# Transformer block with S5, pooling and memory-attention branches, gating and FFN

A Trainium2 kernel in Tile, and a series of changes to it. Each change is traced through the code, then its result is given.

The kernel processes four query tiles of 512 columns, the second with eight extra sample columns, through a normalisation, three branches, gates, an output projection and a feed-forward network. Every fp32 operand of a large matmul is split into a rounded `hi` and a remainder `lo`, and three products accumulate in PSUM. Weights stream through `wr`, `wh` and `wl` slots in the fixed order of `_SEQ`, four ahead. Generators such as `s5_first`, `norm_stats` and `finish` wait in the list `background`, and `step` and `flush` place their parts between foreground instructions. Tracked reads and writes of each tile order the engines, and a tile's slot is freed when all its accesses are done.

## The inputs

The reference program's inputs, by name, type and shape:

~~~text
x_prompt: float32 [1, 2048, 1024]
x_sample: float32 [8, 1, 1024]
mem_prompt: float32 [1, 256, 1024]
cache_mem_k: float32 [1, 8, 256, 4, 128]
cache_mem_v: float32 [1, 8, 256, 4, 128]
state_ssm_re: float32 [1, 8, 32, 64]
state_ssm_im: float32 [1, 8, 32, 64]
state_pool: float32 [1, 8, 15, 512]
g_mix_pre: float32 [1, 1024]
g_mix_post: float32 [1, 1024]
g_ffn_pre: float32 [1, 1024]
g_ffn_post: float32 [1, 1024]
g_mem: float32 [1, 1024]
w_in: float32 [1, 1024, 4608]
w_kv: float32 [1, 1024, 1024]
ssm_lam_re: float32 [1, 32, 64]
ssm_lam_im: float32 [1, 32, 64]
ssm_log_dt: float32 [1, 32]
ssm_b_re: float32 [1, 32, 64, 16]
ssm_b_im: float32 [1, 32, 64, 16]
ssm_c_re: float32 [1, 32, 16, 64]
ssm_c_im: float32 [1, 32, 16, 64]
ssm_d: float32 [1, 512]
ssm_w_glu: float32 [1, 512, 512]
ssm_b_glu: float32 [1, 512]
pool_w: float32 [1, 4, 128, 128]
pool_scale: float32 [1, 512]
w_branch_up: float32 [1, 3, 512, 1024]
w_out: float32 [1, 1024, 1024]
w_ffn_in: float32 [1, 1024, 5632]
w_ffn_out: float32 [1, 2816, 1024]
~~~

## The kernel

This version passes the check below. Parts that the changes do not touch are left out, as marked.

~~~python
import math
from contextlib import ExitStack
import numpy as np
import concourse.bass as bass
import concourse.bacc as bacc
import concourse.tile as tile
from concourse import mybir
from concourse.bass_utils import run_bass_kernel_spmd
from concourse.masks import make_identity
F32 = mybir.dt.float32
F32R = mybir.dt.float32r
I32 = mybir.dt.int32
AF = mybir.ActivationFunctionType
ALU = mybir.AluOpType
AX = mybir.AxisListType.X
MUL, ADD, SUB = ALU.mult, ALU.add, ALU.subtract
P = 128
SEQ = 2048
DM = 1024
KD = DM // P
TQ = 512
NQ = SEQ // TQ
NCK = TQ // 4
NS = 8
QS = 1
BW = 512
NB = BW // P
DFF = 2816
NF = DFF // P
FCH = (6, 6, 5, 5)
FOFF = (0, 6, 12, 17)
NMEM = 256
NH = 4
W520 = TQ + NS
EPS = 1e-6
SCALE = P ** -0.5
GELU_K = 2.0 * math.sqrt(2.0 / math.pi)
MAGIC = 1.5 * 2.0 ** 23
TC_ARGS = {"schedule_with_timeline_sim": True}
AHEAD = 4
STEPS = (2, 3, 1, 1)
ON_POOL = ("us", "gl", "uq")
ORDER = ((1, 2, 0), (0, 1, 2), (0, 1, 2), (0, 1, 2))
def _weight_plan():
    us = [("us", i) for i in range(4)]
    glu = [("gl", i) for i in range(2)]
    proj = [("uq", 0), ("uq", 1), ("KT",), ("V",), ("uq", 2), ("uq", 3)]
    proj += [("up", m) for m in range(NB)] + [("pw",)]
    def gates(b):
        r = []
        for j in range(KD):
            if j % 2 == 0:
                r.append(("ub", b, j // 2))
            r.append(("gt", b, j))
        return r
    wo = [("wo", m) for m in range(KD)]
    ffn = []
    for c in range(len(FCH)):
        for f in range(FOFF[c], FOFF[c] + FCH[c]):
            ffn += [("fa", f), ("fb", f)]
        if c > 0:
            ffn += [("fo", c - 1, m) for m in range(KD)]
    ffn += [("fo", len(FCH) - 1, m) for m in range(KD)]
    seq = [("wk", h) for h in range(NH)] + [("wv", i) for i in range(4)] + us
    for q in range(NQ):
        if q > 0:
            seq += glu
        seq += proj
        for b in ORDER[q]:
            if q == 0 and b == 0:
                seq += glu
            seq += gates(b)
        seq += wo
        if q + 1 < NQ:
            seq += us
        seq += ffn
    return seq
_SEQ = _weight_plan()
_STORED = [k for k in dict.fromkeys(_SEQ) if k[0] not in ("KT", "V")]
_WIDX = {k: i for i, k in enumerate(_STORED)}
def _ncols(key):
    if key[0] == "pw":
        return NB * P
    if key[0] == "fo":
        return FCH[key[1]] * P
    return KD * P
def trunk(ctx, tc, nc, I, O):
    V, S, G, T = nc.vector, nc.scalar, nc.gpsimd, nc.tensor
    pool = ctx.enter_context(tc.tile_pool(name="sb", bufs=1))
    psp = ctx.enter_context(tc.tile_pool(name="ps", bufs=1, space=bass.MemoryType.PSUM))
    drp = ctx.enter_context(tc.tile_pool(name="dr", bufs=1, space=bass.MemoryType.DRAM))
    uid = [0]
    BUFS = {"h": 16, "br": 24, "acc": 8, "xr": 3, "U": 7, "G": 2, "PT": 4, "tmp": 7, "rb": 1, "rb2": 1,
            "ops": 4, "wr": 2, "wh": 4, "wl": 4}
    SIZE = {"tmp": 528, "ops": 512, "G": 512, "wr": 1024, "wh": 1024, "wl": 1024}
    def nm(tag):
        uid[0] += 1
        return f"{tag}_{uid[0]}"
    def slot(tag, dt=F32):
        n = nm(tag)
        return pool.tile([P, SIZE.get(tag, W520)], dt, tag=tag, name=n, bufs=BUFS[tag])
    def small(shape, tag, bufs=1, dt=F32):
        n = nm(tag)
        return pool.tile(shape, dt, tag=tag, name=n, bufs=bufs)
    def psum():
        n = nm("pa")
        return psp.tile([P, 512], F32, tag="pa", name=n, bufs=6)
    def psum2():
        n = nm("pb")
        return psp.tile([P, 512], F32, tag="pb", name=n, bufs=2)
    def dram(shape, name):
        return drp.tile(shape, F32, tag=name, name=name, bufs=1)
    def f(ap):
        return ap.bitcast(F32)
    def split(dst_hi, dst_lo, src, eng=None):
        S.activation(dst_hi, src, AF.Copy)
        (eng or V).tensor_tensor(dst_lo, src, f(dst_hi), SUB)
    def blocks(q):
        return [(0, 256), (256, 264)] if q == QS else [(0, 512)]
    def width(q):
        return W520 if q == QS else TQ
    ident = small([P, P], "ident")
    make_identity(nc, ident)
    ones = small([P, P], "ones")
    V.memset(ones, 1.0)
    gv = small([P, 5, KD], "gv")
    nc.sync.dma_start(gv, I["gvec"])
    g_pre, g_post, g_fpre, g_fpost, g_mem = (gv[:, i, :] for i in range(5))
    cv = small([P, 2, NB], "cv")
    nc.sync.dma_start(cv, I["cvec"])
# ... lines 131 to 145 left out
    background = []
    def step(n=1):
        while n > 0 and background:
            try:
                next(background[0])
                n -= 1
            except StopIteration:
                background.pop(0)
    def flush():
        step(1 << 30)
    seq = _SEQ
    wstate = {"emit": 0, "cur": 0, "buf": {}}
    def w_emit(i):
        key = seq[i]
        n = _ncols(key)
        raw = slot("wr")
        if key[0] == "KT":
            src = d_kt
        elif key[0] == "V":
            src = d_v
        else:
            src = I["w_all"][_WIDX[key]]
        nc.sync.dma_start(raw[:, :n], src[:, :n])
        hi, lo = slot("wh", F32R), slot("wl", F32R)
        split(hi[:, :n], lo[:, :n], raw[:, :n], G if key[0] in ON_POOL else V)
        wstate["buf"][i] = (hi, lo)
    def wget(*key):
        i = wstate["cur"]
        assert seq[i] == key, (seq[i], key)
        while wstate["emit"] <= min(i + AHEAD, len(seq) - 1):
            w_emit(wstate["emit"])
            wstate["emit"] += 1
        wstate["cur"] += 1
        return wstate["buf"].pop(i)
    def mm3(out, wh, wl, rh, rl, start, stop):
        T.matmul(out, lhsT=wh, rhs=rh, start=start, stop=False)
        T.matmul(out, lhsT=wh, rhs=rl, start=False, stop=False)
        T.matmul(out, lhsT=wl, rhs=rh, start=False, stop=stop)
    def mmk(q, ps, w, act, off=0, first=True, last=True):
        hi, lo = w
        nk = len(act)
        bl = blocks(q)
        for k in range(nk):
            sl = slice(off + k * P, off + (k + 1) * P)
            st, sp = first and k == 0, last and k == nk - 1
            ah, al = act[k]
            for p_, (o, n) in zip(ps, bl):
                T.matmul(p_[:, :n], lhsT=hi[:, sl], rhs=ah[:, o:o + n], start=st, stop=False)
                T.matmul(p_[:, :n], lhsT=hi[:, sl], rhs=al[:, o:o + n], start=False, stop=False)
            for p_, (o, n) in zip(ps, bl):
                T.matmul(p_[:, :n], lhsT=lo[:, sl], rhs=ah[:, o:o + n], start=False, stop=sp)
    def pst(q):
        return [psum() for _ in blocks(q)]
    def each(q, ps):
        return [(p_[:, :n], slice(o, o + n)) for p_, (o, n) in zip(ps, blocks(q))]
    def rsqrt_core(d, v, n):
        a = slot("tmp")[:, :n]
        V.tensor_scalar(d.bitcast(I32), v.bitcast(I32), -0.5, float(0x5F3759DF), MUL, ADD)
        V.tensor_scalar(v, v, -0.5, None, MUL)
        for _ in range(3):
            V.tensor_tensor(a, d, d, MUL)
            V.tensor_tensor(a, a, v, MUL)
            V.scalar_tensor_tensor(d, a, 1.5, d, ADD, MUL)
    def rsqrt_mean(dst, sums, bl):
        for o, n in bl:
            ps = psum2()
            T.matmul(ps[:, :n], lhsT=ones, rhs=sums[:, o:o + n], start=True, stop=True)
            v = slot("tmp")[:, :n]
            V.tensor_scalar(v, ps[:, :n], 1.0 / DM, EPS, MUL, ADD)
            rsqrt_core(dst[:, o:o + n], v, n)
    def rsqrt_scaled(dst, sums, r, bl):
        for o, n in bl:
            ps = psum2()
            T.matmul(ps[:, :n], lhsT=ones, rhs=sums[:, o:o + n], start=True, stop=True)
            v = slot("tmp")[:, :n]
            d = dst[:, o:o + n]
            rr = r[:, o:o + n]
            V.tensor_tensor(v, rr, ps[:, :n], MUL)
# ... lines 224 to 227 left out
    def load_x(q, k):
        t = slot("xr")
        nc.sync.dma_start(t[:, :TQ], I["x_t"][q, :, k, :])
        if q == QS:
            nc.sync.dma_start(t[:, TQ:], I["xs_t"][:, k, :])
        return t
    def norm_first(h):
        xs = [slot("br") for _ in range(KD)]
        for k in range(KD):
            nc.sync.dma_start(xs[k][:, :TQ], I["x_t"][0, :, k, :])
        st = slot("tmp")
        for k in range(KD):
            sq = st if k == 0 else slot("tmp")
            S.activation(sq[:, :TQ], xs[k][:, :TQ], AF.Square)
            if k > 0:
                V.tensor_tensor(st[:, :TQ], st[:, :TQ], sq[:, :TQ], ADD)
        yield
        rb = slot("rb2")
        rsqrt_mean(rb, st, [(0, TQ)])
        for k in range(KD):
            t = xs[k][:, :TQ]
            V.scalar_tensor_tensor(t, t, g_pre[:, k:k + 1], rb[:, :TQ], MUL, MUL)
            hi, lo = slot("h", F32R), slot("h", F32R)
            split(hi[:, :TQ], lo[:, :TQ], t)
            h.append((hi, lo))
    def norm_stats(q):
        n = width(q)
        st = slot("tmp")
        for k in range(KD):
            xt = load_x(q, k)
            if k == 0:
                S.activation(st[:, :n], xt[:, :n], AF.Square)
            else:
                sq = slot("tmp")
                S.activation(sq[:, :n], xt[:, :n], AF.Square)
                G.tensor_tensor(st[:, :n], st[:, :n], sq[:, :n], ADD)
            if k % 2:
                yield
        rb = slot("rb")
        rsqrt_mean(rb, st, blocks(q))
        nc.sync.dma_start(d_rb[q, :, :n], rb[:, :n])
        yield
    def norm_apply(q, h):
        n = width(q)
        rb = slot("rb")
        nc.sync.dma_start(rb[:, :n], d_rb[q, :, :n])
        for k in range(KD):
            xt = load_x(q, k)
            t = slot("tmp")
            V.scalar_tensor_tensor(t[:, :n], xt[:, :n], g_pre[:, k:k + 1], rb[:, :n], MUL, MUL)
            hi, lo = slot("h", F32R), slot("h", F32R)
            split(hi[:, :n], lo[:, :n], t[:, :n])
            h.append((hi, lo))
            yield
    def mem_kv(first):
        mt = [slot("br") for _ in range(4)]
        for i in range(4):
            nc.sync.dma_start(mt[i][:, :512], I["mem_t"][:, i, :])
        st, sq = slot("tmp"), slot("tmp")
        S.activation(st[:, :512], mt[0][:, :512], AF.Square)
        for i in range(1, 4):
            sq = slot("tmp")
            S.activation(sq[:, :512], mt[i][:, :512], AF.Square)
            V.tensor_tensor(st[:, :512], st[:, :512], sq[:, :512], ADD)
        V.tensor_tensor(st[:, :256], st[:, :256], st[:, 256:512], ADD)
        rb = slot("rb")
        rsqrt_mean(rb, st, [(0, NMEM)])
        mh, ml = [], []
        for i in range(4):
            hi, lo = slot("br", F32R), slot("br", F32R)
            t = slot("tmp")
            for j in range(2):
                sl = slice(j * NMEM, (j + 1) * NMEM)
                V.scalar_tensor_tensor(t[:, sl], mt[i][:, sl], g_mem[:, 2 * i + j:2 * i + j + 1], rb[:, :NMEM], MUL, MUL)
            split(hi[:, :512], lo[:, :512], t[:, :512])
            for j in range(2):
                sl = slice(j * NMEM, (j + 1) * NMEM)
                mh.append(hi[:, sl])
                ml.append(lo[:, sl])
        next(first)
        for hh in range(NH):
            wh, wl = wget("wk", hh)
            ps = psum()
            for k in range(KD):
                sl = slice(k * P, (k + 1) * P)
                mm3(ps[:, :NMEM], wh[:, sl], wl[:, sl], mh[k], ml[k], k == 0, k == KD - 1)
            t = slot("tmp")
            S.activation(t[:, :NMEM], ps[:, :NMEM], AF.Copy)
            nc.sync.dma_start(d_kt[:, hh * NMEM:(hh + 1) * NMEM], t[:, :NMEM])
            nc.sync.dma_start(O["mk"][:, hh, :], t[:, :NMEM])
        pv = [psum() for _ in range(2)]
        for i in range(4):
            wh, wl = wget("wv", i)
            for kk in range(2):
                k = 2 * i + kk
                sl = slice(kk * BW, (kk + 1) * BW)
                for m in range(2):
                    ms = slice(m * P, (m + 1) * P)
                    T.matmul(pv[m], lhsT=mh[k][:, ms], rhs=wh[:, sl], start=k == 0, stop=False)
                    T.matmul(pv[m], lhsT=mh[k][:, ms], rhs=wl[:, sl], start=False, stop=False)
                    T.matmul(pv[m], lhsT=ml[k][:, ms], rhs=wh[:, sl], start=False, stop=k == KD - 1)
        for m in range(2):
            t = slot("tmp")
            S.activation(t[:, :BW], pv[m], AF.Copy)
            nc.sync.dma_start(d_v[:, m * BW:(m + 1) * BW], t[:, :BW])
            nc.sync.dma_start(O["mv"][:, m, :], t[:, :BW])
    def exp_precise(dst, src, n):
        k, r, p = (slot("tmp")[:, :n] for _ in range(3))
        V.tensor_scalar(k, src, 1.0 / math.log(2.0), MAGIC, MUL, ADD)
        V.tensor_scalar(k, k, -MAGIC, None, ADD)
        V.tensor_scalar(k, k, -126.0, 127.0, ALU.max, ALU.min)
        V.scalar_tensor_tensor(r, k, -0.693359375, src, MUL, ADD)
        V.scalar_tensor_tensor(r, k, 2.12194440e-4, r, MUL, ADD)
        V.tensor_scalar(p, r, 1.0 / 5040.0, None, MUL)
        for c in (1.0 / 720, 1.0 / 120, 1.0 / 24, 1.0 / 6, 0.5, 1.0):
            V.scalar_tensor_tensor(p, p, c, r, ADD, MUL)
        V.tensor_scalar(k.bitcast(I32), k, float(2 ** 23), float(127 * 2 ** 23), MUL, ADD)
        V.scalar_tensor_tensor(dst, p, 1.0, k, ADD, MUL)
    def sincos(sn, cs, th, n):
        k, h2, p = (slot("tmp")[:, :n] for _ in range(3))
        V.tensor_scalar(k, th, 1.0 / (2.0 * math.pi), MAGIC, MUL, ADD)
        V.tensor_scalar(k, k, -MAGIC, None, ADD)
        rest = 2.0 * math.pi
        for bits in (5, 13, 21):
            c = math.floor(rest * 2.0 ** bits) / 2.0 ** bits
            rest -= c
            V.scalar_tensor_tensor(th, k, -c, th, MUL, ADD)
        V.scalar_tensor_tensor(th, k, -rest, th, MUL, ADD)
        V.tensor_scalar(th, th, 0.5, None, MUL)
        V.tensor_tensor(h2, th, th, MUL)
        fac = math.factorial
        V.tensor_scalar(p, h2, 1.0 / fac(13), None, MUL)
        for m in (11, 9, 7, 5, 3):
            V.scalar_tensor_tensor(p, p, (-1.0) ** ((m - 1) // 2) / fac(m), h2, ADD, MUL)
        V.scalar_tensor_tensor(sn, p, 1.0, th, ADD, MUL)
        V.tensor_scalar(p, h2, -1.0 / fac(14), None, MUL)
        for m in (12, 10, 8, 6, 4, 2):
            V.scalar_tensor_tensor(p, p, (-1.0) ** (m // 2) / fac(m), h2, ADD, MUL)
        V.tensor_scalar(p, p, 1.0, None, ADD)
        V.scalar_tensor_tensor(h2, sn, -2.0, sn, MUL, MUL)
        V.tensor_scalar(cs, h2, 1.0, None, ADD)
        V.scalar_tensor_tensor(sn, p, 2.0, sn, MUL, MUL)
    r4 = small([P, 16], "r4")
    apow = {}
    def s5_params():
# ... lines 373 to 380 left out
        V.tensor_tensor(ex[:, 0, :], lr, dt_, MUL)
        V.tensor_scalar(ex[:, 1, :], ex[:, 0, :], 4.0, None, MUL)
        V.tensor_tensor(th[:, 0, :], li, dt_, MUL)
        for m in range(1, 9):
            V.tensor_scalar(th[:, m, :], th[:, 0, :], float(2 ** m), None, MUL)
        mg = small([P, 2, 16], "mg")
        exp_precise(mg.rearrange("p a b -> p (a b)"), ex.rearrange("p a b -> p (a b)"), 32)
        V.tensor_copy(r4, mg[:, 1, :])
        sn, cs = small([P, 9, 16], "sn"), small([P, 9, 16], "cs")
        fl = "p a b -> p (a b)"
        sincos(sn.rearrange(fl), cs.rearrange(fl), th.rearrange(fl), 144)
        ap = small([P, 4, 2, 16], "apow")
        for k in range(4):
            apow[k + 1] = (ap[:, k, 0, :], ap[:, k, 1, :])
        ar, ai = apow[1]
        V.tensor_tensor(ar, mg[:, 0, :], cs[:, 0, :], MUL)
        V.tensor_tensor(ai, mg[:, 0, :], sn[:, 0, :], MUL)
        def cmul(o, x, y):
            V.tensor_tensor(t0, x[0], y[0], MUL)
            V.tensor_tensor(t1, x[1], y[1], MUL)
            V.tensor_tensor(o[0], t0, t1, SUB)
            V.tensor_tensor(t0, x[0], y[1], MUL)
            V.tensor_tensor(t1, x[1], y[0], MUL)
            V.tensor_tensor(o[1], t0, t1, ADD)
# ... lines 405 to 422 left out
    def s5_operators(pre):
# ... lines 424 to 428 left out
        def bc(a, g):
            return a[:, 4 * g:4 * g + 4].unsqueeze(2).to_broadcast([P, 4, 16])
        for g in range(4):
# ... lines 432 to 440 left out
            V.tensor_tensor(t1, bi_, bc(fi, g), MUL)
            V.tensor_tensor(bbr, t0, t1, SUB)
            V.tensor_tensor(t0, bi_, bc(fr, g), MUL)
            V.tensor_tensor(t1, br_, bc(fi, g), MUL)
# ... lines 445 to 449 left out
            for k in range(1, 4):
                a_r, a_i = apow[k]
                V.tensor_tensor(t0, bbr, bc(a_r, g), MUL)
                V.tensor_tensor(t1, bbi, bc(a_i, g), MUL)
                V.tensor_tensor(Bv[0][:, :, 3 - k, :], t0, t1, SUB)
                V.tensor_tensor(t0, bbi, bc(a_r, g), MUL)
                V.tensor_tensor(t1, bbr, bc(a_i, g), MUL)
                V.tensor_tensor(Bv[1][:, :, 3 - k, :], t0, t1, ADD)
            yield
            BD = [slot("br"), slot("br")]
            for c in range(2):
                bd = BD[c][:, :512].rearrange("p (r h s c) -> p r h (s c)", r=4, h=2, s=4)
                G.memset(BD[c][:, :512], 0.0)
                bsrc = Bc[c][:, :256].rearrange("p (r x) -> p r x", r=4)
                for h in range(2):
                    sl = slice(64 * h, 64 * h + 64)
                    S.activation(bd[sl, :, h, :], bsrc[sl], AF.Copy)
                ps = psum2()
                for i in range(4):
                    T.transpose(ps[:, i * P:(i + 1) * P], BD[c][:, i * P:(i + 1) * P], ident)
                ev = slot("br")
                S.activation(ev[:, :512], ps, AF.Copy)
                nc.sync.dma_start(d_ops[g, c], ev[:, :512])
            V.tensor_scalar(t1, ci_, -1.0, None, MUL)
            ps = psum2()
            for i in range(4):
                o = ps[:, i * 16:(i + 1) * 16]
                T.matmul(o, lhsT=BD[0][:, i * P:(i + 1) * P], rhs=cr_[:, i, :], start=True, stop=False)
                T.matmul(o, lhsT=BD[1][:, i * P:(i + 1) * P], rhs=t1[:, i, :], start=False, stop=True)
            kt = slot("tmp")
            ktv = kt[:, :64].rearrange("p (r c) -> p r c", r=4)
            dg = kt[:, 64:128].rearrange("p (r c) -> p r c", r=4)
            V.tensor_tensor(dg, dpp[:, 4 * g:4 * g + 4].unsqueeze(2).to_broadcast([P, 4, 16]),
                            eye.unsqueeze(1).to_broadcast([P, 4, 16]), MUL)
            V.tensor_tensor(ktv, dg, ps[:, :64].rearrange("p (r c) -> p r c", r=4), ADD)
            tp = slot("br")
            G.memset(tp[:, :512], 0.0)
            tpv = tp[:, :512].rearrange("p (r t h c) -> p r h t c", r=4, h=2, t=4)
            for h in range(2):
                for t in range(4):
                    n = 16 * (t + 1)
                    src = 64 * h + 16 * (3 - t)
                    nc.sync.dma_start(tpv[64 * h:64 * h + n, :, h, t, :], ktv[src:src + n])
            nc.sync.dma_start(d_ops[g, 2], tp[:, :512])
            yield
            Wc = [slot("tmp"), slot("tmp")]
            Wv = [t[:, :256].rearrange("p (r s c) -> p r s c", r=4, s=4) for t in Wc]
            for t in range(4):
                a_r, a_i = apow[t + 1]
                V.tensor_tensor(t0, cr_, bc(a_r, g), MUL)
                V.tensor_tensor(t1, ci_, bc(a_i, g), MUL)
                V.tensor_tensor(Wv[0][:, :, t, :], t0, t1, SUB)
                V.tensor_tensor(t0, cr_, bc(a_i, g), MUL)
                V.tensor_tensor(t1, ci_, bc(a_r, g), MUL)
                V.tensor_tensor(t0, t0, t1, ADD)
                V.tensor_scalar(Wv[1][:, :, t, :], t0, -1.0, None, MUL)
            for c in range(2):
                wd = slot("br")
                G.memset(wd[:, :512], 0.0)
                wdv = wd[:, :512].rearrange("p (r t h c) -> p r h t c", r=4, h=2, t=4)
                wsrc = Wc[c][:, :256].rearrange("p (r t c) -> p r t c", r=4, t=4)
                for h in range(2):
                    sl = slice(64 * h, 64 * h + 64)
                    S.activation(wdv[sl, :, h], wsrc[sl], AF.Copy)
                nc.sync.dma_start(d_ops[g, 3 + c], wd[:, :512])
            yield
            tc_, ts_ = slot("br"), slot("br")
            u0 = slot("tmp")
            u1 = slot("tmp")
            C3 = tc_[:, :512].rearrange("p (r n) -> p r n", r=4)
            S3 = ts_[:, :512].rearrange("p (r n) -> p r n", r=4)
            sl4 = slice(4 * g, 4 * g + 4)
            V.tensor_copy(C3[:, :, 0], cs[:, 2, sl4])
            V.tensor_copy(S3[:, :, 0], sn[:, 2, sl4])
            for j in range(7):
                n = 1 << j
                cb = cs[:, 2 + j, sl4].unsqueeze(2).to_broadcast([P, 4, n])
                sb_ = sn[:, 2 + j, sl4].unsqueeze(2).to_broadcast([P, 4, n])
                a0 = u0[:, :4 * n].rearrange("p (r n) -> p r n", r=4)
                a1 = u1[:, :4 * n].rearrange("p (r n) -> p r n", r=4)
# ... lines 530 to 539 left out
    def ssm_project(q, h):
        ps = [psum() for _ in range(4)]
        pss = psum2() if q == QS else None
        for i in range(4):
            wh, wl = wget("us", i)
            for kk in range(2):
                k = 2 * i + kk
                sl = slice(kk * BW, (kk + 1) * BW)
                hi, lo = h[k]
                st, sp = k == 0, k == KD - 1
                outs = [(ps[s], slice(s * P, (s + 1) * P)) for s in range(4)]
                if pss is not None:
                    outs.append((pss[:NS, :], slice(TQ, W520)))
                for o, cs_ in outs:
                    T.matmul(o, lhsT=hi[:, cs_], rhs=wh[:, sl], start=st, stop=False)
                    T.matmul(o, lhsT=hi[:, cs_], rhs=wl[:, sl], start=False, stop=False)
                    T.matmul(o, lhsT=lo[:, cs_], rhs=wh[:, sl], start=False, stop=sp)
        U = [slot("U") for _ in range(4)]
        for s in range(4):
            for g in range(4):
                dst = U[g][:, :512].rearrange("p (x s c) -> p x s c", x=8, s=4)[:, :, s, :]
                src = ps[s][:, g * P:(g + 1) * P].rearrange("p (x c) -> p x c", x=8)
                S.activation(dst, src, AF.Copy)
        us = None
        if pss is not None:
            us = slot("U")[:NS, :BW]
            S.activation(us, pss[:NS, :], AF.Copy)
        return U, us
    def s5_group(q, g, U, us, out):
        def op(i):
            t = slot("ops")
            nc.sync.dma_start(t, d_ops[g, i])
            return t
# ... lines 573 to 576 left out
        Ut = slot("U")
        S.activation(Ut[:, :512], pu, AF.Copy)
        yield
        e = []
        for B in (Bre, Bim):
# ... lines 582 to 642 left out
        yield
    def s5(q, U, us, out):
        for g in range(4):
            yield from s5_group(q, g, U[g], us, out)
    def gelu(dst, src):
        S.activation(dst, src, AF.Square)
        V.tensor_scalar(dst, dst, 0.044715, 1.0, MUL, ADD)
        V.tensor_tensor(dst, dst, src, MUL)
        S.activation(dst, dst, AF.Sigmoid, scale=GELU_K)
        V.tensor_tensor(dst, dst, src, MUL)
    def sample_state(g, us, Bre, Bim):
        ut = []
        for s in (0, 3):
# ... lines 656 to 703 left out
    def glu(q, yT):
        n = width(q)
        act = []
        for m in range(NB):
            hi, lo = slot("br", F32R), slot("br", F32R)
            split(hi[:, :n], lo[:, :n], yT[m][:, :n])
            act.append((hi, lo))
        out = []
        for i in range(2):
            w = wget("gl", i)
            for mi in range(2):
                m = 2 * i + mi
                ps = pst(q)
                mmk(q, ps, w, act, off=mi * NB * P)
                t = slot("tmp")
                for p_, sl in each(q, ps):
                    S.activation(t[:, sl], p_, AF.Sigmoid, bias=bglu[:, m:m + 1])
                V.tensor_tensor(t[:, :n], t[:, :n], yT[m][:, :n], MUL)
                hi, lo = slot("br", F32R), slot("br", F32R)
                split(hi[:, :n], lo[:, :n], t[:, :n])
                out.append((hi, lo))
        return out
    def pool_project(q, m, h):
        n = width(q)
        w = wget("up", m)
        ps = pst(q)
        mmk(q, ps, w, h)
        pbt = slot("tmp")
        pb = pbt[:, :528].rearrange("p (s c) -> p s c", s=4)
        for i, (p_, (o, nn)) in enumerate(zip(ps, blocks(q))):
            ns = min(nn, TQ) // P
            s0 = o // P
            S.activation(pb[:, s0:s0 + ns, 4:132], p_[:, :ns * P].rearrange("p (s c) -> p s c", c=P), AF.Copy)
        V.tensor_copy(pb[:, :, 0:4], hist[:, m])
        V.tensor_copy(hist[:, m], pb[:, :, 128:132])
        win = 2 << m
        A = slot("tmp")[:, :528].rearrange("p (s c) -> p s c", s=4)
        G.tensor_tensor(A[:, 1:4, 0:132], pb[:, 1:4, 0:132], pb[:, 0:3, 0:132], ADD)
        G.tensor_tensor(A[:, 0, 1:132], pb[:, 0, 1:132], pb[:, 3, 0:131], ADD)
        if m >= 1:
            B = slot("tmp")[:, :528].rearrange("p (s c) -> p s c", s=4)
            G.tensor_tensor(B[:, 2:4, 1:132], A[:, 2:4, 1:132], A[:, 0:2, 1:132], ADD)
            G.tensor_tensor(B[:, 0:2, 1:132], A[:, 0:2, 1:132], A[:, 2:4, 0:131], ADD)
            A = B
        if m >= 2:
            B = slot("tmp")[:, :528].rearrange("p (s c) -> p s c", s=4)
            G.tensor_tensor(B[:, :, 2:132], A[:, :, 2:132], A[:, :, 1:131], ADD)
            A = B
        if m >= 3:
            B = slot("tmp")[:, :528].rearrange("p (s c) -> p s c", s=4)
            G.tensor_tensor(B[:, :, 4:132], A[:, :, 4:132], A[:, :, 2:130], ADD)
            A = B
        if q == 0:
            V.tensor_tensor(A[:, :, 4:8], A[:, :, 4:8], ptab[:, m], MUL)
        pd = slot("tmp")
        V.scalar_tensor_tensor(pd[:, :TQ].rearrange("p (s c) -> p s c", s=4), A[:, :, 4:132], 1.0 / win,
                               pb[:, :, 4:132], MUL, SUB)
        if q == QS:
            hs = small([P, NS, 16], "hs", 1)
            nc.sync.dma_start(hs[:, :, 0:15], I["sp_t"][:, m])
            V.tensor_copy(hs[:, :, 15], ps[-1][:, 256:264])
            nc.sync.dma_start(O["sp"][:, m], hs[:, :, 1:16])
            sm = small([P, NS], "sm", 2)
            V.tensor_reduce(sm, hs[:, :, 16 - win:16], AX, ADD)
            V.scalar_tensor_tensor(pd[:, TQ:W520], sm, 1.0 / win, hs[:, :, 15], MUL, SUB)
        hi, lo = slot("br", F32R), slot("br", F32R)
        split(hi[:, :n], lo[:, :n], pd[:, :n])
        return hi, lo
    def pool_mix(q, m, pd, w):
        ps = pst(q)
        mmk(q, ps, w, [pd], off=m * P)
        hi, lo = slot("br", F32R), slot("br", F32R)
        sc = pscale[:, m:m + 1]
        for p_, sl in each(q, ps):
            S.activation(hi[:, sl], p_, AF.Copy, scale=sc)
            V.scalar_tensor_tensor(lo[:, sl], p_, sc, f(hi[:, sl]), MUL, SUB)
        return hi, lo
    def q_project(q, m, h, qs):
        w = wget("uq", m)
        ps = pst(q)
        mmk(q, ps, w, h)
        hi, lo = slot("br", F32R), slot("br", F32R)
        for p_, sl in each(q, ps):
            e = min(sl.stop, TQ)
            nn = e - sl.start
            S.activation(hi[:, sl.start:e], p_[:, :nn], AF.Copy)
            V.tensor_tensor(lo[:, sl.start:e], p_[:, :nn], f(hi[:, sl.start:e]), SUB)
        if q == QS:
            V.tensor_copy(qs[:, m, :], ps[-1][:, 256:264])
        return hi, lo
    def scores(q, m, qt, KT):
        hi, lo = qt
        ks = slice(m * NMEM, (m + 1) * NMEM)
        es = []
        for half in range(2):
            ps = psum()
            for j in range(2):
                ts_ = slice((2 * half + j) * P, (2 * half + j + 1) * P)
                o = ps[:, j * NMEM:(j + 1) * NMEM]
                T.matmul(o, lhsT=hi[:, ts_], rhs=KT[0][:, ks], start=True, stop=False)
                T.matmul(o, lhsT=hi[:, ts_], rhs=KT[1][:, ks], start=False, stop=False)
                T.matmul(o, lhsT=lo[:, ts_], rhs=KT[0][:, ks], start=False, stop=True)
            mx = small([P, 6], "mx", 2)
            V.tensor_reduce(mx[:, 0:2], ps.rearrange("p (j m) -> p j m", j=2), AX, ALU.max)
            V.tensor_scalar(mx[:, 0:2], mx[:, 0:2], -SCALE, None, MUL)
            e = slot("tmp")
            for j in range(2):
                sl = slice(j * NMEM, (j + 1) * NMEM)
                S.activation(e[:, sl], ps[:, sl], AF.Exp, bias=mx[:, j:j + 1], scale=SCALE, accum_out=mx[:, 2 + j:3 + j])
            V.reciprocal(mx[:, 4:6], mx[:, 2:4])
            for j in range(2):
                sl = slice(j * NMEM, (j + 1) * NMEM)
                V.tensor_scalar(e[:, sl], e[:, sl], mx[:, 4 + j:5 + j], None, MUL)
            es.append(e)
        return es
    def attend(q, m, es, Vw):
        pp = [psum2() for _ in range(2)]
        for half in range(2):
            for j in range(2):
                s = 2 * half + j
                for mt in range(2):
                    T.transpose(pp[mt][:, s * P:(s + 1) * P],
                                es[half][:, j * NMEM + mt * P:j * NMEM + (mt + 1) * P], ident)
        pT = [slot("PT", F32R) for _ in range(4)]
        for mt in range(2):
            split(pT[2 * mt][:, :TQ], pT[2 * mt + 1][:, :TQ], pp[mt])
        po = psum()
        for mt in range(2):
            vs = slice(mt * BW + m * P, mt * BW + (m + 1) * P)
            mm3(po, Vw[0][:, vs], Vw[1][:, vs], pT[2 * mt][:, :TQ], pT[2 * mt + 1][:, :TQ], mt == 0, mt == 1)
        oh, ol = slot("br", F32R), slot("br", F32R)
        split(oh[:, :TQ], ol[:, :TQ], po)
        return oh, ol
    def sample_attention(qs, o_mem):
# ... lines 838 to 868 left out
        for b in range(NS):
            for hp in range(2):
# ... lines 871 to 876 left out
                V.tensor_reduce(os_[:, b, 2 * hp:2 * hp + 2], vc[:, :512].rearrange("p (h m) -> p h m", h=2), AX, ADD)
                yield
        for m in range(NH):
            hi, lo = o_mem[m]
            split(hi[:, TQ:W520], lo[:, TQ:W520], os_[:, :, m])
        yield
    def projections(q, h, br):
        qs = small([P, NH, NS], "qs") if q == QS else None
        o_mem, pd, es, qt = [], [], {}, []
        qt.append(q_project(q, 0, h, qs))
        step(2 if q == 0 else 0)
        qt.append(q_project(q, 1, h, qs))
        KT = wget("KT")
        es[0] = scores(q, 0, qt[0], KT)
        Vw = wget("V")
        step(2 if q == 0 else 0)
        qt.append(q_project(q, 2, h, qs))
        o_mem.append(attend(q, 0, es[0], Vw))
        es[1] = scores(q, 1, qt[1], KT)
        step(2 if q == 0 else 0)
        qt.append(q_project(q, 3, h, qs))
        o_mem.append(attend(q, 1, es[1], Vw))
        es[2] = scores(q, 2, qt[2], KT)
        step(2 if q == 0 else 0)
        pd.append(pool_project(q, 0, h))
        o_mem.append(attend(q, 2, es[2], Vw))
        es[3] = scores(q, 3, qt[3], KT)
        step(2 if q == 0 else 0)
        pd.append(pool_project(q, 1, h))
        o_mem.append(attend(q, 3, es[3], Vw))
        step(2 if q == 0 else 0)
        for m in (2, 3):
            pd.append(pool_project(q, m, h))
            step(2 if q == 0 else 0)
        w = wget("pw")
        br[1] = [pool_mix(q, m, pd[m], w) for m in range(NB)]
        br[2] = o_mem
        if q == QS:
            background.append(sample_attention(qs, o_mem))
    def gates(q, b, first, last, h, ob, acc, out):
        n = width(q)
        wub = None
        for j in range(KD):
            if j % 2 == 0:
                wub = wget("ub", b, j // 2)
            wg = wget("gt", b, j)
            pg = pst(q)
            mmk(q, pg, wg, h)
            pu = pst(q)
            mmk(q, pu, wub, ob, off=(j % 2) * NB * P)
            step(STEPS[q])
            if first:
                acc.append(slot("acc"))
            t = acc[j] if first else slot("tmp")
            for (g_, sl), (u_, _) in zip(each(q, pg), each(q, pu)):
                S.activation(t[:, sl], g_, AF.Sigmoid)
                V.tensor_tensor(t[:, sl], t[:, sl], u_, MUL)
            if not first:
                (V if last else G).tensor_tensor(acc[j][:, :n], acc[j][:, :n], t[:, :n], ADD)
            if last:
                hi, lo = slot("br", F32R), slot("br", F32R)
                split(hi[:, :n], lo[:, :n], acc[j][:, :n])
                out.append((hi, lo))
    def out_project(q, mg):
        n = width(q)
        z, st = [], slot("tmp")
        for m in range(KD):
            w = wget("wo", m)
            ps = pst(q)
            mmk(q, ps, w, mg)
            zt = slot("acc")
            sq = st if m == 0 else slot("tmp")
            for p_, sl in each(q, ps):
                S.activation(sq[:, sl], p_, AF.Square)
                S.activation(zt[:, sl], p_, AF.Copy, scale=g_post[:, m:m + 1])
            if m > 0:
                V.tensor_tensor(st[:, :n], st[:, :n], sq[:, :n], ADD)
            z.append(zt)
            step()
        return z, st
    def residual(q, z, st):
        n = width(q)
        rb = slot("rb")
        rsqrt_mean(rb, st, blocks(q))
        st2 = slot("tmp")
        h2 = []
        for k in range(KD):
            xt = load_x(q, k)
            zk = z[k][:, :n]
            V.tensor_tensor(zk, zk, rb[:, :n], MUL)
            G.tensor_tensor(zk, zk, xt[:, :n], ADD)
            nc.sync.dma_start(d_x2[q, k, :, :n], zk)
            hi, lo = slot("h", F32R), slot("h", F32R)
            gk = g_fpre[:, k:k + 1]
            S.activation(hi[:, :n], zk, AF.Copy, scale=gk)
            V.scalar_tensor_tensor(lo[:, :n], zk, gk, f(hi[:, :n]), MUL, SUB)
            h2.append((hi, lo))
            sq = st2 if k == 0 else slot("tmp")
            S.activation(sq[:, :n], zk, AF.Square)
            if k > 0:
                G.tensor_tensor(st2[:, :n], st2[:, :n], sq[:, :n], ADD)
        rb2 = slot("rb2")
        rsqrt_mean(rb2, st2, blocks(q))
        return h2, rb2
    def ffn_in(q, c, h2, rb2):
        n = width(q)
        out = []
# ... lines 984 to 1002 left out
    def ffn_out(q, c, ft, z, last):
        n = width(q)
        st = slot("tmp") if last else None
        for m in range(KD):
# ... lines 1007 to 1011 left out
            for p_, sl in each(q, ps):
                if c == 0:
                    S.activation(z[m][:, sl], p_, AF.Copy)
                else:
                    V.tensor_tensor(z[m][:, sl], z[m][:, sl], p_, ADD)
            if last:
                sq = st if m == 0 else slot("tmp")
                S.activation(sq[:, :n], z[m][:, :n], AF.Square)
                if m > 0:
                    V.tensor_tensor(st[:, :n], st[:, :n], sq[:, :n], ADD)
            if m % 2:
                step()
        return st
    def finish(q, z, st, rb2):
        n = width(q)
        rb = slot("rb")
        rsqrt_scaled(rb, st, rb2, blocks(q))
        yield
        for k in range(KD):
            xt = slot("xr")
            nc.sync.dma_start(xt[:, :n], d_x2[q, k, :, :n])
            zk = z[k][:, :n]
            V.scalar_tensor_tensor(zk, zk, g_fpost[:, k:k + 1], rb[:, :n], MUL, MUL)
            (V if q == NQ - 1 and k % 2 else G).tensor_tensor(zk, zk, xt[:, :n], ADD)
            nc.sync.dma_start(O["y_t"][q, :, k, :], z[k][:, :TQ])
            if q == QS:
                nc.sync.dma_start(O["ys_t"][:, k, :], z[k][:, TQ:W520])
            yield
    def run(*gens):
        for gen in gens:
            for _ in gen:
                pass
    def s5_first(U, yT):
        pre = s5_params()
        yield
        ops = s5_operators(pre)
        for g in range(4):
            for mark in ops:
                yield
                if mark == "done":
                    break
            yield from s5_group(0, g, U[g], None, yT)
    h = []
    first = norm_first(h)
    mem_kv(first)
    run(first)
    yT = []
    U, us = ssm_project(0, h)
    background.append(s5_first(U, yT))
    for q in range(NQ):
        br = [None] * 3
        if q > 0:
            br[0] = glu(q, yT)
            step(1)
        projections(q, h, br)
        acc, mg = [], []
        for i, b in enumerate(ORDER[q]):
            if b == 0 and q == 0:
                flush()
                br[0] = glu(q, yT)
            if b == 2 and q == QS:
                flush()
            if i == 1 and q + 1 < NQ:
                background.append(norm_stats(q + 1))
            gates(q, b, i == 0, i == 2, h, br[b], acc, mg)
        flush()
        h = []
        if q + 1 < NQ:
            background.append(norm_apply(q + 1, h))
        z, st = out_project(q, mg)
        flush()
        h2, rb2 = residual(q, z, st)
        if q + 1 < NQ:
            U, us = ssm_project(q + 1, h)
            yT = []
# ... lines 1087 to 1104 left out
_OUTS = {
# ... lines 1106 to 1108 left out
def _pack(a):
# ... lines 1110 to 1112 left out
    def kt(w):
        k = w.shape[0] // P
        return w.reshape(k, P, -1).transpose(1, 0, 2).reshape(P, -1)
# ... lines 1116 to 1170 left out
    d["eye16"] = c(np.tile(np.eye(16, dtype=np.float32), (8, 1)))
# ... lines 1172 to 1176 left out
    return d
def kernel(**inputs):
    arrays = _pack({k: np.asarray(v) for k, v in inputs.items()})
    nc = bacc.Bacc("TRN2", target_bir_lowering=False, num_devices=1)
    I = {k: nc.dram_tensor("in_" + k, v.shape, F32, kind="ExternalInput").ap() for k, v in arrays.items()}
    O = {k: nc.dram_tensor("out_" + k, s, F32, kind="ExternalOutput").ap() for k, s in _OUTS.items()}
    with tile.TileContext(nc, **TC_ARGS) as tc, ExitStack() as ctx:
        trunk(ctx, tc, nc, I, O)
    res = run_bass_kernel_spmd(nc, [{"in_" + k: v for k, v in arrays.items()}], core_ids=[0]).results[0]
    o = {k: res["out_" + k] for k in _OUTS}
    y = o["y_t"].reshape(NQ, P, KD, 4, NCK).transpose(0, 4, 3, 2, 1).reshape(1, SEQ, DM)
    ys = o["ys_t"].transpose(2, 1, 0).reshape(NS, 1, DM)
    hp = [o["hp"][:, i].reshape(2, 64, 16).transpose(2, 0, 1).reshape(1, 1, 32, 64) for i in range(2)]
# ... lines 1190 to 1196 left out
~~~

## The check

Each version is built for the chip and then run in the instruction-level simulator with its race detector on. The run must end, and the outputs must be finite and agree with the reference within bounds. A version can fail by a data race (a PSUM bank conflict among them), a semaphore race, a deadlock, NaN or inf, wrong values, a read of memory that it has not written, or a refusal by the build. The simulator fills memory that was never written with NaN and refuses most reads of bytes that still belong to an earlier tile. Tile gives a tile its slot at its first write; tiles of one tag take their slots in the order in which the code first writes them, while other ready work may be reordered; a deadlock over slots is found when the kernel is built.

## Change 1, to the kernel above

~~~diff
--- before.py
+++ after.py
@@ -893,21 +893,21 @@
         qt.append(q_project(q, 2, h, qs))
         o_mem.append(attend(q, 0, es[0], Vw))
         es[1] = scores(q, 1, qt[1], KT)
-        step(2 if q == 0 else 0)
+        step()
         qt.append(q_project(q, 3, h, qs))
         o_mem.append(attend(q, 1, es[1], Vw))
         es[2] = scores(q, 2, qt[2], KT)
-        step(2 if q == 0 else 0)
+        step()
         pd.append(pool_project(q, 0, h))
         o_mem.append(attend(q, 2, es[2], Vw))
         es[3] = scores(q, 3, qt[3], KT)
-        step(2 if q == 0 else 0)
+        step()
         pd.append(pool_project(q, 1, h))
         o_mem.append(attend(q, 3, es[3], Vw))
-        step(2 if q == 0 else 0)
+        step()
         for m in (2, 3):
             pd.append(pool_project(q, m, h))
-            step(2 if q == 0 else 0)
+            step()
         w = wget("pw")
         br[1] = [pool_mix(q, m, pd[m], w) for m in range(NB)]
         br[2] = o_mem
~~~

The change makes six later calls in `projections` a plain `step()`, so the background list advances one part there for every `q`, where it advanced two for `q == 0` and none otherwise. Two things are to be checked: whether the parts of `s5_first` that move into `gates` find `br` and `tmp` slots beside `br[1]` and `br[2]`, and whether `finish` parts run between `scores` and `attend` wait on no later release.

`projections` now runs 2 + 2 + 6 = 10 parts of `s5_first` for `q == 0` instead of 16, so six parts move into `gates`. There `br[1]` and `br[2]` hold eight `br` tiles each, leaving 8 of 24. The printed operator parts hold at most four at once: two `BD` with their `ev` copies, then `tp`, one `wd` at a time, and `tc_` with `ts_`. `step(STEPS[q])` stands before that iteration's `slot("tmp")`, so the foreground holds none of the seven `tmp` slots. The moved parts fit, and the kernel above already runs the parts from the seventeenth on there.

For `q > 0`, `glu` has already read all four `yT` entries, so `s5` is drained and `finish` is at the head. `step(1)` runs its `rsqrt_scaled` part, which takes `rb`; the six calls run `k` from 0 to 5. Each takes one of three `xr` slots, read by the addition in the same part, and updates `zk` in place. Where `q + 1 < NQ`, `norm_stats`, the next to want `rb`, joins the list later. No part needs anything from `attend`.

Verdict: it passes the check.

Result: the version passed the check.

## Change 2, to the kernel above

~~~diff
--- before.py
+++ after.py
@@ -459,7 +459,7 @@
             BD = [slot("br"), slot("br")]
             for c in range(2):
                 bd = BD[c][:, :512].rearrange("p (r h s c) -> p r h (s c)", r=4, h=2, s=4)
-                G.memset(BD[c][:, :512], 0.0)
+                V.memset(BD[c][:, :512], 0.0)
                 bsrc = Bc[c][:, :256].rearrange("p (r x) -> p r x", r=4)
                 for h in range(2):
                     sl = slice(64 * h, 64 * h + 64)
@@ -483,7 +483,7 @@
                             eye.unsqueeze(1).to_broadcast([P, 4, 16]), MUL)
             V.tensor_tensor(ktv, dg, ps[:, :64].rearrange("p (r c) -> p r c", r=4), ADD)
             tp = slot("br")
-            G.memset(tp[:, :512], 0.0)
+            V.memset(tp[:, :512], 0.0)
             tpv = tp[:, :512].rearrange("p (r t h c) -> p r h t c", r=4, h=2, t=4)
             for h in range(2):
                 for t in range(4):
@@ -505,7 +505,7 @@
                 V.tensor_scalar(Wv[1][:, :, t, :], t0, -1.0, None, MUL)
             for c in range(2):
                 wd = slot("br")
-                G.memset(wd[:, :512], 0.0)
+                V.memset(wd[:, :512], 0.0)
                 wdv = wd[:, :512].rearrange("p (r t h c) -> p r h t c", r=4, h=2, t=4)
                 wsrc = Wc[c][:, :256].rearrange("p (r t c) -> p r t c", r=4, t=4)
                 for h in range(2):
~~~

The change moves the zero fills of the `BD`, `tp` and `wd` tiles in `s5_operators` from the GpSimd engine to the Vector engine. Two things are to be checked: whether each fill is ordered before the `S.activation` copies and `nc.sync` DMAs that write parts of the same tile, and whether a Vector fill waiting for a `br` slot depends only on releases that need no later Vector instruction.

Each fill is the first write of a fresh tile and covers `[:, :512]`. Two `S.activation` copies then write inside each `BD` tile, eight `nc.sync.dma_start` calls (two `h`, four `t`) write inside `tp`, and two `S.activation` copies write inside each `wd`. All of them overlap the filled bytes and stand after the fill, so tracked write-after-write makes them wait for it, whichever engine fills. The transposes, matmuls and stores that read these tiles come later still. The bytes written are the same zeros.

The fill has no input and keeps its place in the `br` order. While `s5_first` runs, the foreground holds at most 16 of 24 `br` tiles: four `pd` pairs with four `o_mem` pairs, then `br[1]` with `br[2]`. The printed operator parts need at most four of the other eight. The slot a fill takes is therefore unused, or was left by a tile whose transposes, matmuls, copies and stores were traced before the fill. No later Vector instruction stands in that chain.

Verdict: it passes the check.

Result: the version passed the check.

## Change 3, on top of change 1

~~~diff
--- before.py
+++ after.py
@@ -36,10 +36,7 @@
 SCALE = P ** -0.5
 GELU_K = 2.0 * math.sqrt(2.0 / math.pi)
 MAGIC = 1.5 * 2.0 ** 23
-TC_ARGS = {"schedule_with_timeline_sim": True}
 AHEAD = 4
-STEPS = (2, 3, 1, 1)
-ON_POOL = ("us", "gl", "uq")
 ORDER = ((1, 2, 0), (0, 1, 2), (0, 1, 2), (0, 1, 2))
 def _weight_plan():
     us = [("us", i) for i in range(4)]
@@ -112,9 +109,9 @@
         return drp.tile(shape, F32, tag=name, name=name, bufs=1)
     def f(ap):
         return ap.bitcast(F32)
-    def split(dst_hi, dst_lo, src, eng=None):
+    def split(dst_hi, dst_lo, src):
         S.activation(dst_hi, src, AF.Copy)
-        (eng or V).tensor_tensor(dst_lo, src, f(dst_hi), SUB)
+        V.tensor_tensor(dst_lo, src, f(dst_hi), SUB)
     def blocks(q):
         return [(0, 256), (256, 264)] if q == QS else [(0, 512)]
     def width(q):
@@ -167,7 +164,7 @@
             src = I["w_all"][_WIDX[key]]
         nc.sync.dma_start(raw[:, :n], src[:, :n])
         hi, lo = slot("wh", F32R), slot("wl", F32R)
-        split(hi[:, :n], lo[:, :n], raw[:, :n], G if key[0] in ON_POOL else V)
+        split(hi[:, :n], lo[:, :n], raw[:, :n])
         wstate["buf"][i] = (hi, lo)
     def wget(*key):
         i = wstate["cur"]
@@ -231,25 +228,6 @@
         if q == QS:
             nc.sync.dma_start(t[:, TQ:], I["xs_t"][:, k, :])
         return t
-    def norm_first(h):
-        xs = [slot("br") for _ in range(KD)]
-        for k in range(KD):
-            nc.sync.dma_start(xs[k][:, :TQ], I["x_t"][0, :, k, :])
-        st = slot("tmp")
-        for k in range(KD):
-            sq = st if k == 0 else slot("tmp")
-            S.activation(sq[:, :TQ], xs[k][:, :TQ], AF.Square)
-            if k > 0:
-                V.tensor_tensor(st[:, :TQ], st[:, :TQ], sq[:, :TQ], ADD)
-        yield
-        rb = slot("rb2")
-        rsqrt_mean(rb, st, [(0, TQ)])
-        for k in range(KD):
-            t = xs[k][:, :TQ]
-            V.scalar_tensor_tensor(t, t, g_pre[:, k:k + 1], rb[:, :TQ], MUL, MUL)
-            hi, lo = slot("h", F32R), slot("h", F32R)
-            split(hi[:, :TQ], lo[:, :TQ], t)
-            h.append((hi, lo))
     def norm_stats(q):
         n = width(q)
         st = slot("tmp")
@@ -279,7 +257,7 @@
             split(hi[:, :n], lo[:, :n], t[:, :n])
             h.append((hi, lo))
             yield
-    def mem_kv(first):
+    def mem_kv():
         mt = [slot("br") for _ in range(4)]
         for i in range(4):
             nc.sync.dma_start(mt[i][:, :512], I["mem_t"][:, i, :])
@@ -304,7 +282,6 @@
                 sl = slice(j * NMEM, (j + 1) * NMEM)
                 mh.append(hi[:, sl])
                 ml.append(lo[:, sl])
-        next(first)
         for hh in range(NH):
             wh, wl = wget("wk", hh)
             ps = psum()
@@ -559,7 +536,10 @@
             for g in range(4):
                 dst = U[g][:, :512].rearrange("p (x s c) -> p x s c", x=8, s=4)[:, :, s, :]
                 src = ps[s][:, g * P:(g + 1) * P].rearrange("p (x c) -> p x c", x=8)
-                S.activation(dst, src, AF.Copy)
+                if g % 2:
+                    S.activation(dst, src, AF.Copy)
+                else:
+                    V.tensor_copy(dst, src)
         us = None
         if pss is not None:
             us = slot("U")[:NS, :BW]
@@ -884,12 +864,12 @@
         qs = small([P, NH, NS], "qs") if q == QS else None
         o_mem, pd, es, qt = [], [], {}, []
         qt.append(q_project(q, 0, h, qs))
-        step(2 if q == 0 else 0)
+        step()
         qt.append(q_project(q, 1, h, qs))
         KT = wget("KT")
         es[0] = scores(q, 0, qt[0], KT)
         Vw = wget("V")
-        step(2 if q == 0 else 0)
+        step()
         qt.append(q_project(q, 2, h, qs))
         o_mem.append(attend(q, 0, es[0], Vw))
         es[1] = scores(q, 1, qt[1], KT)
@@ -924,7 +904,6 @@
             mmk(q, pg, wg, h)
             pu = pst(q)
             mmk(q, pu, wub, ob, off=(j % 2) * NB * P)
-            step(STEPS[q])
             if first:
                 acc.append(slot("acc"))
             t = acc[j] if first else slot("tmp")
@@ -937,6 +916,7 @@
                 hi, lo = slot("br", F32R), slot("br", F32R)
                 split(hi[:, :n], lo[:, :n], acc[j][:, :n])
                 out.append((hi, lo))
+            step()
     def out_project(q, mg):
         n = width(q)
         z, st = [], slot("tmp")
@@ -964,7 +944,7 @@
             xt = load_x(q, k)
             zk = z[k][:, :n]
             V.tensor_tensor(zk, zk, rb[:, :n], MUL)
-            G.tensor_tensor(zk, zk, xt[:, :n], ADD)
+            V.tensor_tensor(zk, zk, xt[:, :n], ADD)
             nc.sync.dma_start(d_x2[q, k, :, :n], zk)
             hi, lo = slot("h", F32R), slot("h", F32R)
             gk = g_fpre[:, k:k + 1]
@@ -1032,7 +1012,7 @@
             nc.sync.dma_start(xt[:, :n], d_x2[q, k, :, :n])
             zk = z[k][:, :n]
             V.scalar_tensor_tensor(zk, zk, g_fpost[:, k:k + 1], rb[:, :n], MUL, MUL)
-            (V if q == NQ - 1 and k % 2 else G).tensor_tensor(zk, zk, xt[:, :n], ADD)
+            V.tensor_tensor(zk, zk, xt[:, :n], ADD)
             nc.sync.dma_start(O["y_t"][q, :, k, :], z[k][:, :TQ])
             if q == QS:
                 nc.sync.dma_start(O["ys_t"][:, k, :], z[k][:, TQ:W520])
@@ -1051,10 +1031,10 @@
                 if mark == "done":
                     break
             yield from s5_group(0, g, U[g], None, yT)
+    mem_kv()
+    run(norm_stats(0))
     h = []
-    first = norm_first(h)
-    mem_kv(first)
-    run(first)
+    run(norm_apply(0, h))
     yT = []
     U, us = ssm_project(0, h)
     background.append(s5_first(U, yT))
@@ -1062,7 +1042,6 @@
         br = [None] * 3
         if q > 0:
             br[0] = glu(q, yT)
-            step(1)
         projections(q, h, br)
         acc, mg = [], []
         for i, b in enumerate(ORDER[q]):
@@ -1180,7 +1159,7 @@
     nc = bacc.Bacc("TRN2", target_bir_lowering=False, num_devices=1)
     I = {k: nc.dram_tensor("in_" + k, v.shape, F32, kind="ExternalInput").ap() for k, v in arrays.items()}
     O = {k: nc.dram_tensor("out_" + k, s, F32, kind="ExternalOutput").ap() for k, s in _OUTS.items()}
-    with tile.TileContext(nc, **TC_ARGS) as tc, ExitStack() as ctx:
+    with tile.TileContext(nc) as tc, ExitStack() as ctx:
         trunk(ctx, tc, nc, I, O)
     res = run_bass_kernel_spmd(nc, [{"in_" + k: v for k, v in arrays.items()}], core_ids=[0]).results[0]
     o = {k: res["out_" + k] for k in _OUTS}
~~~

The change drops the `TC_ARGS` scheduling option, `norm_first` and the Pool variants of several operations, alternates engines in `ssm_project`, and places one `step()` at the end of each `gates` iteration. Two things are to be checked: whether `finish` has released a `z` tile by each first write of `acc[j]`, and whether `norm_apply(0, h)` gets the single `rb` slot and reads `d_rb` after `norm_stats(0)` stored it.

`projections` now makes eight `step()` calls for every `q`. For `q > 0`, `glu` has read every `yT` entry, so `s5` is drained and `finish` is at the head. Its first part runs `rsqrt_scaled`, and the next seven run `k` from 0 to 6, each ending the use of one `z[k]`. At `acc[0]` seven of the eight `acc` slots are thus free in traced order. The `step()` closing `j == 0` runs `k == 7` before `acc[1]`, so every `acc[j]` finds a slot.

`mem_kv` last reads its `rb` before `norm_stats(0)` writes its own, whose last reader is the store into `d_rb`. `run` exhausts that generator before `norm_apply(0, h)` starts. The load there needs the one `rb` slot, which the finished store frees, and it also reads what the store wrote, so it follows the store on both counts.

In `ssm_project` two engines now read each `ps[s]`. The Trainium skill's PSUM page makes simultaneous access to one bank an error; tracking by bank serialises these copies.

Verdict: it passes the check.

Result: the version passed the check.

## Change 4, on top of change 3

~~~diff
--- before.py
+++ after.py
@@ -746,7 +746,7 @@
             sm = small([P, NS], "sm", 2)
             V.tensor_reduce(sm, hs[:, :, 16 - win:16], AX, ADD)
             V.scalar_tensor_tensor(pd[:, TQ:W520], sm, 1.0 / win, hs[:, :, 15], MUL, SUB)
-        hi, lo = slot("br", F32R), slot("br", F32R)
+        hi, lo = slot("PT", F32R), slot("PT", F32R)
         split(hi[:, :n], lo[:, :n], pd[:, :n])
         return hi, lo
     def pool_mix(q, m, pd, w):
~~~

The change takes the `hi` and `lo` tiles that `pool_project` returns from the tag `PT` instead of `br`. Two things are to be checked: whether the four `PT` slots suffice for the `pd` pairs held until `pool_mix` together with the four `pT` tiles of each `attend`, and whether a `PT` slot holds all `n` columns of `pd` when `q == QS`.

`PT` has four slots. `pool_project(q, 0, h)` follows `attend(q, 1, es[1], Vw)` and keeps two of them until `pool_mix`, called after all four `pool_project` calls. `attend` for `m == 2` manages with the other two: `mm3` for `mt == 0` reads only `pT[0]` and `pT[1]` and frees them for `pT[2]` and `pT[3]`. `pool_project(q, 1, h)` then takes that pair for `pd[1]`, and four of four are held.

In `attend(q, 3, es[3], Vw)`, already at `q == 0`, the activation in `split` must first write `pT[0]` and waits for a slot. Only the matmuls of `pool_mix` on `pd[0]` and `pd[1]` free one. They write `ps` tiles of tag `pa`, which are first written in code order, behind the `po` of this `attend`. The first write of `po` is the `mm3` that reads `pT[0]`. So `pT[0]` waits for `pool_mix`, `pool_mix` for `po`, and `po` for `pT[0]`.

As to width, `SIZE` has no `PT` entry, so a slot has `W520` = 520 columns, exactly `width(1)`. The count alone deadlocks the build.

Verdict: it deadlocks.

Result: the version deadlocked.

~~~text
DeadlockException: Deadlock detected!
Tile h0_1047_5393 (needed by I-5394, InstDMACopy from kernel.py::647) is waiting for a slot of tag 'h0' of pool 'sb' (bufs=1); all of that tag's slots are held by h0_926_4734.
Tile hs_1628_8472 (needed by I-8473, InstDMACopy from kernel.py::743) is waiting for a slot of tag 'hs' of pool 'sb' (bufs=1); all of that tag's slots are held by hs_1599_8326.
Tile xr_624_3276 (needed by I-3277, InstDMACopy from kernel.py::227) is waiting for a slot of tag 'xr' of pool 'sb' (bufs=3); all of that tag's slots are held by xr_619_3260, xr_620_3264, xr_622_3270.
Tile wh_283_1323 (needed by I-1325, InstActivation from kernel.py::113) is waiting for a slot of tag 'wh' of pool 'sb' (bufs=4); all of that tag's slots are held by wh_150_621, wh_200_906, wh_225_1033, wh_255_1177.
[cut]
~~~

## Change 5, on top of change 3

~~~diff
--- before.py
+++ after.py
@@ -363,7 +363,7 @@
         mg = small([P, 2, 16], "mg")
         exp_precise(mg.rearrange("p a b -> p (a b)"), ex.rearrange("p a b -> p (a b)"), 32)
         V.tensor_copy(r4, mg[:, 1, :])
-        sn, cs = small([P, 9, 16], "sn"), small([P, 9, 16], "cs")
+        sn, cs = (slot("PT")[:, :144].rearrange("p (a b) -> p a b", a=9) for _ in range(2))
         fl = "p a b -> p (a b)"
         sincos(sn.rearrange(fl), cs.rearrange(fl), th.rearrange(fl), 144)
         ap = small([P, 4, 2, 16], "apow")
~~~

The change places `sn` and `cs` of `s5_params` in 144-column views of two `PT` slots instead of tiles with tags of their own. Two things are to be checked: whether the reshaped views give `sincos` and later readers the same 9 by 16 layout, and whether `attend` can get its four `pT` tiles while `sn` and `cs` live until their last read in `s5_operators`.

`slot("PT")` is an F32 tile of 520 columns. Splitting columns 0 to 143 with `a=9` puts element (a, b) at column 16a + b, and `sn.rearrange(fl)` merges them back into the same 144 consecutive columns for `sincos`, in step with `th`. Later reads such as `cs[:, 2 + j, sl4]` reach index 8 at `j == 6`, inside nine rows of 16. The layout is the one the readers expect.

`s5_params` runs in the first `step()` of `projections` for `q == 0`, so `sn` and `cs` hold two of four slots until the reads with `g == 3`, which lie beyond that function's eight parts. Each `attend` of `q == 0` has two. The `split` for `mt == 0` fills `pT[0]` and `pT[1]`; `mm3` for `mt == 0` needs only these two of the four and is ready work, and its three matmuls release both. `pT[2]` and `pT[3]` follow from `pp[1]`, already in its own bank. No `attend` waits for the release of `sn` and `cs`, and `flush()` ends `s5_first` before `q == 1`, so no circle forms.

Verdict: it passes the check.

Result: the version passed the check.

## Change 6, on top of change 3

~~~diff
--- before.py
+++ after.py
@@ -944,7 +944,7 @@
             xt = load_x(q, k)
             zk = z[k][:, :n]
             V.tensor_tensor(zk, zk, rb[:, :n], MUL)
-            V.tensor_tensor(zk, zk, xt[:, :n], ADD)
+            G.tensor_tensor(zk, zk, xt[:, :n], ADD)
             nc.sync.dma_start(d_x2[q, k, :, :n], zk)
             hi, lo = slot("h", F32R), slot("h", F32R)
             gk = g_fpre[:, k:k + 1]
@@ -1012,7 +1012,7 @@
             nc.sync.dma_start(xt[:, :n], d_x2[q, k, :, :n])
             zk = z[k][:, :n]
             V.scalar_tensor_tensor(zk, zk, g_fpost[:, k:k + 1], rb[:, :n], MUL, MUL)
-            V.tensor_tensor(zk, zk, xt[:, :n], ADD)
+            (V if q == NQ - 1 and k % 2 else G).tensor_tensor(zk, zk, xt[:, :n], ADD)
             nc.sync.dma_start(O["y_t"][q, :, k, :], z[k][:, :TQ])
             if q == QS:
                 nc.sync.dma_start(O["ys_t"][:, k, :], z[k][:, TQ:W520])
~~~

The change moves the addition of `xt` to `zk` in `residual` to the GpSimd engine, and likewise in `finish` except for odd `k` in the last `q`. Two things are to be checked: whether the `d_x2` store and the `hi`, `lo` and `sq` computations in `residual` wait for the sum, and whether the output stores and `xr` slot reuse in `finish` wait for whichever engine adds.

In `residual` the Vector engine scales `zk` by `rb`, then `G.tensor_tensor(zk, zk, xt[:, :n], ADD)` reads and rewrites the same columns. The store to `d_x2`, the activation into `hi`, the Vector operation into `lo` and the `Square` into `sq` all read `zk` and stand after that line. Tracked read-after-write makes each wait for the GpSimd sum, and the sum itself waits for the scaling and for the load of `xt`. `zk` and `xt` lie in SBUF; the Trainium skill's PSUM page bars GpSimd only from PSUM. All readers see the sum.

In `finish` every `k` has its own `z[k]` and its own `xt`. For `q == 3` odd `k` adds on Vector and even `k` on GpSimd; otherwise GpSimd adds. The stores to `O["y_t"]` and `O["ys_t"]` read `z[k]` after the one addition that wrote it. That addition is also the only reader of `xt`, so its `xr` slot is released when the chosen engine completes. A load finding all three slots taken waits for readers traced before it, and none of these needs that load.

Verdict: it passes the check.

Result: the version passed the check.

## Change 7, to the kernel above

~~~diff
--- before.py
+++ after.py
@@ -924,7 +924,6 @@
             mmk(q, pg, wg, h)
             pu = pst(q)
             mmk(q, pu, wub, ob, off=(j % 2) * NB * P)
-            step(STEPS[q])
             if first:
                 acc.append(slot("acc"))
             t = acc[j] if first else slot("tmp")
@@ -937,6 +936,7 @@
                 hi, lo = slot("br", F32R), slot("br", F32R)
                 split(hi[:, :n], lo[:, :n], acc[j][:, :n])
                 out.append((hi, lo))
+            step()
     def out_project(q, mg):
         n = width(q)
         z, st = [], slot("tmp")
~~~

The change removes `step(STEPS[q])` before the accumulator tile is taken in `gates` and adds one `step()` at the end of each iteration. Two things are to be checked: whether the `z` tiles that `finish` still holds are released without waiting on the first write of `acc[j]`, and whether background parts deferred from `gates` to `flush()` find their `br` and `tmp` slots there.

For `q > 0`, `glu` has read all of `yT`, so `finish` is at the head and `step(1)` has run its `rsqrt_scaled` part. Iteration `j` of the first `gates` call now traces the write of `acc[j]` before the closing `step()` that brings `finish` with `k == j`. At that write the eight `acc` slots hold `z[j]` to `z[7]` and `acc[0]` to `acc[j-1]`, so the Sigmoid activation waits for `z[j]`. The part for `k == j` reads `xt`, `zk`, `rb` and `g_fpost`, and neither `acc`, `pg` nor `pu`. Its `xr` slot comes from loads whose readers were traced earlier. It is ready work, runs past the blocked activation and releases `z[j]`.

For `q == 0`, 16 parts run in `projections` and 16 in `gates` with `b` 1 and 2; the rest go to the `flush()` before `glu`. By then `br[1]` and `br[2]` have had their last `mmk` reads, `mg` is still empty, and each `t` has been added. The foreground holds none of the 24 `br` and seven `tmp` slots, so the deferred parts have more room there. For `q == QS`, at the `flush()` before `b == 2`, the foreground holds the eight `br` tiles of `br[2]` and no `tmp` tile.

Verdict: it passes the check.

Result: the version passed the check.

## Change 8, on top of change 3

~~~diff
--- before.py
+++ after.py
@@ -877,17 +877,17 @@
         qt.append(q_project(q, 3, h, qs))
         o_mem.append(attend(q, 1, es[1], Vw))
         es[2] = scores(q, 2, qt[2], KT)
-        step()
+        step(2 if q == 0 else 0)
         pd.append(pool_project(q, 0, h))
         o_mem.append(attend(q, 2, es[2], Vw))
         es[3] = scores(q, 3, qt[3], KT)
-        step()
+        step(2 if q == 0 else 0)
         pd.append(pool_project(q, 1, h))
         o_mem.append(attend(q, 3, es[3], Vw))
-        step()
+        step(2 if q == 0 else 0)
         for m in (2, 3):
             pd.append(pool_project(q, m, h))
-            step()
+            step(2 if q == 0 else 0)
         w = wget("pw")
         br[1] = [pool_mix(q, m, pd[m], w) for m in range(NB)]
         br[2] = o_mem
~~~

The change turns five later `step()` calls in `projections` into `step(2 if q == 0 else 0)`, leaving the first three calls as they are. Two things are to be checked: whether `finish` has advanced far enough for `q > 0` that each `acc[j]` in `gates` finds a released slot, and whether two parts of `s5_first` per call find `tmp` and `br` slots beside the live `es`, `pd` and `o_mem`.

For `q > 0` only the first three calls in `projections` advance the list. `glu` has read all of `yT`, so `finish` is at the head: one part runs `rsqrt_scaled`, the others `k == 0` and `k == 1`, which end the use of `z[0]` and `z[1]`. `acc[0]` takes one of these slots. The `step()` closing iteration `j` of `gates` then runs `k == j + 2`, before `acc[j + 1]` is written. Each `acc[j]` up to `acc[6]` thus meets `j + 2` releases traced ahead of it, and `acc[7]` all eight, with `z[7]` at the end of `j == 5`. All eight find slots in plain traced order.

For `q == 0` the five calls run ten parts. At the first two, one `es` pair holds two of seven `tmp` slots; at the last three, none. The foreground holds 6, 8, 12, 14 and 16 of 24 `br` tiles in turn, counting `qt`, `o_mem` and `pd`. Two parts in one call follow each other, and the printed operator tiles end within their part: at most four `br`, and two `tmp` such as `Wc` or `u0` with `u1`. With the two `Bc` tiles, which cross a `yield` and whose tag is not printed, this is at most six `br` or four `tmp`. They fit into eight `br` and five `tmp`.

Verdict: it passes the check.

Result: the version passed the check.
